# Splitting the first head's query rotation and decay into pieces and moving the rotation behind the forward state scan

A Trainium2 kernel in raw Bass, reviewed for correctness before it was run.

## The reference

~~~python
import jax, jax.numpy as jnp
from jax import lax
import numpy as np
D_MODEL = 1024
BATCH = 1
SEQ = 2048
DEPTH = 1
MIX_WIDTH = D_MODEL
RET_WIDTH = MIX_WIDTH // 2
CONV_WIDTH = MIX_WIDTH - RET_WIDTH
RET_HEADS = 4
RET_HEAD_DIM = RET_WIDTH // RET_HEADS
CHUNK = 128
CONV_KERNEL = 31
MEM_LEN = 256
XATTN_HEADS = 4
XATTN_HEAD_DIM = D_MODEL // XATTN_HEADS
D_FF = 4 * D_MODEL
ROPE_THETA = 10000.0
EPS = 1e-6
IN_COLS = 4 * RET_WIDTH + 2 * CONV_WIDTH
kernel_name = "hybrid_retention_conformer_xattn_block"
def rmsnorm(x, w):
    xf = x.astype(jnp.float32)
    y = xf * lax.rsqrt(jnp.mean(xf * xf, axis=-1, keepdims=True) + EPS)
    return (y * w.astype(jnp.float32)).astype(x.dtype)
def layernorm(x, w, b):
    xf = x.astype(jnp.float32)
    mu = jnp.mean(xf, axis=-1, keepdims=True)
    var = jnp.mean(jnp.square(xf - mu), axis=-1, keepdims=True)
    y = (xf - mu) * lax.rsqrt(var + EPS)
    return y * w.astype(jnp.float32) + b.astype(jnp.float32)
def rotary(x, positions):
    dh = x.shape[-1]
    half = dh // 2
    inv_freq = ROPE_THETA ** (-jnp.arange(half, dtype=jnp.float32) / half)
    ang = positions.astype(jnp.float32)[..., None] * inv_freq
    cos = jnp.cos(ang)[:, :, None, :]
    sin = jnp.sin(ang)[:, :, None, :]
    xf = x.astype(jnp.float32)
    x1, x2 = xf[..., :half], xf[..., half:]
    return jnp.concatenate([x1 * cos - x2 * sin, x2 * cos + x1 * sin], axis=-1)
def to_chunks(t):
    b, s, h, d = t.shape
    return t.reshape(b, s // CHUNK, CHUNK, h, d).transpose(0, 3, 1, 2, 4)
def from_chunks(t):
    b, h, nc, c, d = t.shape
    return t.transpose(0, 2, 3, 1, 4).reshape(b, nc * c, h, d)
def retention_chunkwise(q, k, v, log_gamma, include_diag):
    c = q.shape[3]
    idx = jnp.arange(c, dtype=jnp.float32)
    diff = idx[:, None] - idx[None, :]
    mask = (diff >= 0) if include_diag else (diff > 0)
    decay_in = jnp.where(mask[None], jnp.exp(log_gamma[:, None, None] * jnp.maximum(diff, 0.0)[None]), 0.0)
    scores = jnp.einsum('bhnqd,bhnkd->bhnqk', q, k) * decay_in[None, :, None]
    inner = jnp.einsum('bhnqk,bhnkd->bhnqd', scores, v)
    zeta = jnp.exp(log_gamma[:, None] * (c - 1 - idx)[None])
    chunk_kv = jnp.einsum('bhnkd,bhnke->bhnde', k * zeta[None, :, None, :, None], v)
    chunk_decay = jnp.exp(log_gamma * c)[None, :, None, None]
    def step(state, kv_n):
        return chunk_decay * state + kv_n, state
    init = jnp.zeros(chunk_kv.shape[:2] + chunk_kv.shape[3:], jnp.float32)
    _, r_prev = lax.scan(step, init, jnp.moveaxis(chunk_kv, 2, 0))
    r_prev = jnp.moveaxis(r_prev, 0, 2)
    xi = jnp.exp(log_gamma[:, None] * (idx + 1.0)[None])
    cross = jnp.einsum('bhnqd,bhnde->bhnqe', q * xi[None, :, None, :, None], r_prev)
    return inner + cross
def retention_group(proj_q, proj_k, proj_v, proj_g, positions, decay_f, decay_b, gn_w, gn_b):
    b, s, _ = proj_q.shape
    q = rotary(proj_q.reshape(b, s, RET_HEADS, RET_HEAD_DIM), positions)
    k = rotary(proj_k.reshape(b, s, RET_HEADS, RET_HEAD_DIM), positions) * (RET_HEAD_DIM ** -0.5)
    v = proj_v.reshape(b, s, RET_HEADS, RET_HEAD_DIM).astype(jnp.float32)
    lg_f = jax.nn.log_sigmoid(decay_f.astype(jnp.float32))
    lg_b = jax.nn.log_sigmoid(decay_b.astype(jnp.float32))
    y_f = from_chunks(retention_chunkwise(to_chunks(q), to_chunks(k), to_chunks(v), lg_f, True))
    y_b = from_chunks(retention_chunkwise(to_chunks(q[:, ::-1]), to_chunks(k[:, ::-1]),
                                          to_chunks(v[:, ::-1]), lg_b, False))[:, ::-1]
    y = y_f + y_b
    mu = jnp.mean(y, axis=-1, keepdims=True)
    var = jnp.mean(jnp.square(y - mu), axis=-1, keepdims=True)
    y = ((y - mu) * lax.rsqrt(var + EPS)).reshape(b, s, RET_WIDTH)
    y = y * gn_w.astype(jnp.float32) + gn_b.astype(jnp.float32)
    return (jax.nn.silu(proj_g.astype(jnp.float32)) * y).astype(proj_q.dtype)
def conformer_conv_group(proj_a, proj_b, conv_w, conv_b, ln_w, ln_b):
    u = proj_a * jax.nn.sigmoid(proj_b)
    pad = CONV_KERNEL // 2
    y = lax.conv_general_dilated(u, conv_w, window_strides=(1,), padding=((pad, pad),),
                                 dimension_numbers=('NWC', 'WIO', 'NWC'),
                                 feature_group_count=CONV_WIDTH) + conv_b
    y = layernorm(y, ln_w, ln_b)
    return jax.nn.silu(y).astype(proj_a.dtype)
def memory_cross_attention(h, m, w_q, w_kv, w_o):
    b, s, _ = h.shape
    q = (h @ w_q).reshape(b, s, XATTN_HEADS, XATTN_HEAD_DIM)
    kv = m @ w_kv
    k = kv[..., :D_MODEL].reshape(b, m.shape[1], XATTN_HEADS, XATTN_HEAD_DIM)
    v = kv[..., D_MODEL:].reshape(b, m.shape[1], XATTN_HEADS, XATTN_HEAD_DIM)
    scores = jnp.einsum('bshd,bmhd->bhsm', q.astype(jnp.float32), k.astype(jnp.float32)) * (XATTN_HEAD_DIM ** -0.5)
    p = jax.nn.softmax(scores, axis=-1)
    o = jnp.einsum('bhsm,bmhd->bshd', p, v.astype(jnp.float32)).reshape(b, s, D_MODEL)
    return o.astype(h.dtype) @ w_o
def setup_inputs(seed: int = 0) -> dict:
    key = jax.random.key(seed)
    ks = jax.random.split(key, 24)
    f32 = jnp.float32
    def nrm(k, shape, scale):
        return jax.random.normal(k, shape, f32) * scale
    def gain(k, shape):
        return 1.0 + 0.05 * jax.random.normal(k, shape, f32)
    g0 = 1.0 - 2.0 ** (-5.0 - np.arange(RET_HEADS, dtype=np.float32))
    base_logit = jnp.asarray(np.log(g0) - np.log1p(-g0), f32)
    return {
        "x": jax.random.normal(ks[0], (BATCH, SEQ, D_MODEL), f32),
        "mem": jax.random.normal(ks[1], (BATCH, MEM_LEN, D_MODEL), f32),
        "positions": jnp.broadcast_to(jnp.arange(SEQ, dtype=jnp.int32), (BATCH, SEQ)),
        "mix_norm_w": gain(ks[2], (DEPTH, D_MODEL)),
        "w_in": nrm(ks[3], (DEPTH, D_MODEL, IN_COLS), D_MODEL ** -0.5),
        "ret_decay_f": base_logit[None] + 0.1 * jax.random.normal(ks[4], (DEPTH, RET_HEADS), f32),
        "ret_decay_b": base_logit[None] + 0.1 * jax.random.normal(ks[5], (DEPTH, RET_HEADS), f32),
        "ret_gn_w": gain(ks[6], (DEPTH, RET_WIDTH)),
        "ret_gn_b": nrm(ks[7], (DEPTH, RET_WIDTH), 0.02),
        "conv_w": nrm(ks[8], (DEPTH, CONV_KERNEL, 1, CONV_WIDTH), CONV_KERNEL ** -0.5),
        "conv_b": nrm(ks[9], (DEPTH, CONV_WIDTH), 0.02),
        "conv_ln_w": gain(ks[10], (DEPTH, CONV_WIDTH)),
        "conv_ln_b": nrm(ks[11], (DEPTH, CONV_WIDTH), 0.02),
        "w_out": nrm(ks[12], (DEPTH, MIX_WIDTH, D_MODEL), MIX_WIDTH ** -0.5),
        "xattn_norm_w": gain(ks[13], (DEPTH, D_MODEL)),
        "mem_norm_w": gain(ks[14], (DEPTH, D_MODEL)),
        "w_xq": nrm(ks[15], (DEPTH, D_MODEL, D_MODEL), D_MODEL ** -0.5),
        "w_xkv": nrm(ks[16], (DEPTH, D_MODEL, 2 * D_MODEL), D_MODEL ** -0.5),
        "w_xo": nrm(ks[17], (DEPTH, D_MODEL, D_MODEL), D_MODEL ** -0.5),
        "mlp_norm_w": gain(ks[18], (DEPTH, D_MODEL)),
        "w_ff1": nrm(ks[19], (DEPTH, D_MODEL, D_FF), D_MODEL ** -0.5),
        "w_ff2": nrm(ks[20], (DEPTH, D_FF, D_MODEL), D_FF ** -0.5),
        "final_norm_w": gain(ks[21], (D_MODEL,)),
    }
def reference(x, mem, positions, mix_norm_w, w_in, ret_decay_f, ret_decay_b, ret_gn_w, ret_gn_b,
              conv_w, conv_b, conv_ln_w, conv_ln_b, w_out, xattn_norm_w, mem_norm_w,
              w_xq, w_xkv, w_xo, mlp_norm_w, w_ff1, w_ff2, final_norm_w):
    R = RET_WIDTH
    for l in range(DEPTH):
        h = rmsnorm(x, mix_norm_w[l])
        proj = h @ w_in[l]
        p_q, p_k, p_v, p_g = proj[..., :R], proj[..., R:2 * R], proj[..., 2 * R:3 * R], proj[..., 3 * R:4 * R]
        p_a = proj[..., 4 * R:4 * R + CONV_WIDTH]
        p_b = proj[..., 4 * R + CONV_WIDTH:]
        y_ret = retention_group(p_q, p_k, p_v, p_g, positions, ret_decay_f[l], ret_decay_b[l],
                                ret_gn_w[l], ret_gn_b[l])
        y_conv = conformer_conv_group(p_a, p_b, conv_w[l], conv_b[l], conv_ln_w[l], conv_ln_b[l])
        x = x + jnp.concatenate([y_ret, y_conv], axis=-1) @ w_out[l]
        x = x + memory_cross_attention(rmsnorm(x, xattn_norm_w[l]), rmsnorm(mem, mem_norm_w[l]),
                                       w_xq[l], w_xkv[l], w_xo[l])
        hm = rmsnorm(x, mlp_norm_w[l])
        x = x + jnp.square(jax.nn.relu(hm @ w_ff1[l])) @ w_ff2[l]
    return rmsnorm(x, final_norm_w)
_drawn_inputs = setup_inputs
def setup_inputs(seed=0):
    import zlib
    import numpy as np
    out = dict(_drawn_inputs(seed))
    spreads = {}
    factors = {'ret_gn_w': 2.829,
     'ret_gn_b': 7.245,
     'conv_b': 3.812,
     'conv_ln_b': 6.903,
     'xattn_norm_w': 8.0,
     'mem_norm_w': 8.0,
     'mlp_norm_w': 6.601}
    for name, (base, spread) in spreads.items():
        noise = np.random.default_rng([zlib.crc32(name.encode()), seed]).standard_normal(out[name].shape)
        drawn = base * np.exp(spread * noise) if base else spread * noise
        out[name] = __import__('jax').numpy.asarray(drawn.astype(out[name].dtype))
    for name, factor in factors.items():
        out[name] = (out[name] * factor).astype(out[name].dtype)
    return out
~~~

## The kernel before

This version passed the check below.

Parts that the change does not touch are left out, as marked.

~~~python
from contextlib import ExitStack
import numpy as np
import concourse.bass as bass
from concourse import mybir
F32 = mybir.dt.float32
F32R = mybir.dt.float32r
I32 = mybir.dt.int32
ALU = mybir.AluOpType
ACT = mybir.ActivationFunctionType
AX = mybir.AxisListType
P = 128
ROPE_THETA = 10000.0
EPS = 1e-6
MAGIC = 1.5 * 2.0 ** 23
TWO_PI_PARTS = (6.28125, 0.0019340515136718750, 1.2556440196931362e-06)
def build(nc, x, mem, positions, mix_norm_w, w_in, ret_decay_f, ret_decay_b, ret_gn_w, ret_gn_b,
          conv_w, conv_b, conv_ln_w, conv_ln_b, w_out, xattn_norm_w, mem_norm_w,
          w_xq, w_xkv, w_xo, mlp_norm_w, w_ff1, w_ff2, final_norm_w, rope_freq, out):
    S, D = x.shape[1], x.shape[2]
    M = mem.shape[1]
    KT = D // P
    NC = 512
    NS = S // NC
    HALF = S // 2
    NH = HALF // NC
    R = ret_gn_w.shape[1]
    CW = conv_b.shape[1]
    CT = CW // P
    TAPS = conv_w.shape[1]
    PAD = TAPS // 2
    HEADS = ret_decay_f.shape[1]
    HD = R // HEADS
    CH = S // P
    XH = 4
    XHD = D // XH
    FF = w_ff1.shape[2]
    FG = FF // D
    KSCALE = float(HD) ** -0.5
    XSCALE = float(XHD) ** -0.5
    assert HD == P and CT == HEADS == XH == NS == 4 and KT == 8 and NH == 2 and M == 2 * P and TAPS == 31
    COL = {"q": 0, "k": 4, "v": 8, "g": 12, "a": 16, "b": 20}
    ORDER = ["b0", "b1", "V0", "b2", "b3", "a0", "a1", "V1", "a2", "a3", "q0", "q1", "O0", "q2", "q3",
             "k0", "k1", "O1", "k2", "k3", "v0", "v1", "K0", "T0", "v2", "M0", "v3",
             "g0", "g1", "K1", "T1", "g2", "M1", "g3"]
    GI, GP = {}, 0
# ... lines 46 to 48 left out
    SLOT = {"b": 0, "V0": 1, "a": 1, "V1": 0, "q": 0, "O0": 1, "k": 1, "O1": 0, "v": 0, "K0": 1, "Q0": 1, "g": 1, "K1": 0, "Q1": 0}
    NTH = {name: [m for m in SLOT if SLOT[m] == s].index(name) for name, s in SLOT.items()}
    FILLS = 7
    SPLIT = {name: i for i, name in enumerate(m for m in SLOT if m[0] != "Q")}
    BP = len(SPLIT)
    PB = GP // 4
    G_HALF0 = HEADS * GP
    G_XO = NH * KT
    G_FF = G_XO + NH * KT
    G_PER_HALF = G_FF + FG * 2 * NH * KT
    J_HALF0 = HEADS * BP
    J_FF = KT
    J_PER_HALF = J_FF + FG * 2 * KT
    H_XO, H_FF = 16, 32
    H_PER_HALF = H_FF + FG * 16
    Q_PER_HALF = 48
    S_FIRST = ((0, 0), (0, 1), (1, 0), (1, 1))
    N_FIRST = ((0, 0), (1, 0), (0, 1), (1, 1))
    proj_d = nc.dram_tensor("proj_d", [16, P, S], F32).ap()
    conv_d = nc.dram_tensor("conv_d", [CT, P, S], F32).ap()
    y_d = nc.dram_tensor("y_d", [KT, P, S], F32).ap()
    wqk_d = nc.dram_tensor("wqk_d", [XH, 2, P, KT, M], F32).ap()
    vwo_d = nc.dram_tensor("vwo_d", [2, KT, P, D], F32).ap()
    tab_d = nc.dram_tensor("tab_d", [2, P, S], F32).ap()
    es = ExitStack()
    with es:
        def sem(name):
            return es.enter_context(nc.semaphore(name))
        def alloc(stack, name, shape, dt):
            return stack.enter_context(nc.sbuf_tensor(name, shape, dt))
# ... lines 79 to 100 left out
        V_MIX, V_MEM, V_XN, V_MLP, V_FIN, V_CB, V_LNW, V_LNB, V_GNW, V_GNB = 0, 8, 16, 24, 32, 40, 44, 48, 52, 56
        ps = es.enter_context(nc.psum_tensor("ps", [P, 8, NC], F32))
# ... lines 103 to 159 left out
        with ExitStack() as s3:
# ... lines 161 to 178 left out
            Y_ORDER = [0, 1, 2, 4, 5, 6, 7, 3]
            Y_AT = [0, 1, 2, 4, 3, 7, 6, 5]
            DOWN = (3, 2, 1, 0)
            TURNS = ((3, 2, 1, 0),) * (HEADS - 1) + ((0, 1, 2, 3),)
            REGION = ((wrr, wb), (whi, wlo))
# ... lines 184 to 188 left out
        w_hi = sem("w_hi")
        w_ready = sem("w_ready")
        mm_done = sem("mm_done")
        bank_free = sem("bank_free")
        proj_free = [sem(f"proj_free{b}") for b in range(4)]
        x_in = [[sem(f"x_in{u}{t}") for t in range(4)] for u in range(2)]
        mem_in = sem("mem_in")
        x_sq, x_rt, x_rc = sem("x_sq"), sem("x_rt"), sem("x_rc")
        x_sc = sem("x_sc")
        xt_mm, hi0, xt_free = sem("xt_mm"), sem("hi0"), sem("xt_free")
        pad_ok = sem("pad_ok")
        conv_step, acc_st = sem("conv_step"), sem("acc_st")
        st_st = [sem(f"st_st{n}") for n in range(NS)]
        kv_hi = sem("kv_hi")
        wt_hi, o_mm, m_mm = sem("wt_hi"), sem("o_mm"), sem("m_mm")
        pre_hi, pre_lo = sem("pre_hi"), sem("pre_lo")
        pre_st = [sem("pre_st0"), sem("pre_st1")]
        G0 = 4
        DEC_LIN = 10 + HEADS
        DEC_EXP = 2 + 4 * HEADS
        def released(eng, g):
            eng.wait_ge(bank_free, g + 1 + G0)
        def bank_left(eng, c, item, extra=0):
            g = GI[item] + extra
            eng.wait_ge(proj_free[g % 4], PB * c + g // 4 + 1)
        def wait_alone(eng, which, value):
            eng.wait_ge(which, value)
            eng.sem_inc(passed, 1)
        def leave_phase(eng):
            eng.drain().then_inc(phase, 1)
        def end_phase(eng, n):
            leave_phase(eng)
            eng.wait_ge(phase, 5 * n)
        def start_at_one(eng, *semaphores):
            for which in semaphores:
                eng.sem_inc(which, 1)
        block = es.enter_context(nc.Block())
        l_q, l_qs, l_k, l_ks, l_v, l_g = (sem(n) for n in ("l_q", "l_qs", "l_k", "l_ks", "l_v", "l_g"))
        tab_in, tab, tab_sin, tab_st = (sem(n) for n in ("tab_in", "tab", "tab_sin", "tab_st"))
        dec_in, iot, dec_dve, dec_act = (sem(n) for n in ("dec_in", "iot", "dec_dve", "dec_act"))
        l_sin, l_cos, dpos, dlin, zero_st = sem("l_sin"), sem("l_cos"), sem("dpos"), sem("dlin"), sem("zero_st")
        p_qs, p_ks, p_qc, p_kc, p_qf = sem("p_qs"), sem("p_ks"), sem("p_qc"), sem("p_kc"), sem("p_qf")
        r_q, r_k, q_rot, k_rot = sem("r_q"), sem("r_k"), sem("q_rotd"), sem("k_rotd")
        kt_mm, vt_mm, kt_ev, vt_ev = sem("kt_mm"), sem("vt_mm"), sem("kt_ev"), sem("vt_ev")
        v2, v_sum, v_cen = sem("v2"), sem("v_sum"), sem("v_cen")
        kvf_mm, kvb_mm, f_scan, b_scan = sem("kvf_mm"), sem("kvb_mm"), sem("f_scan"), sem("b_scan")
        s_mm, s_ev, y_mm, y_sq = sem("s_mm"), sem("s_ev"), sem("y_mm"), sem("y_sq")
        y_red, y_std, y_rc, y_nrm, yt_mm = sem("y_red"), sem("y_std"), sem("y_rc"), sem("y_nrm"), sem("yt_mm")
        y_aff, y_out, y_st = sem("y_aff"), sem("y_out"), sem("y_st")
        c_in = [sem("c_in0"), sem("c_in1")]
        c_me, c_cen, c_sq, c_va, c_std, c_rc, c_mul, c_out, c_st = (
            sem(n) for n in ("c_me", "c_cen", "c_sq", "c_va", "c_std", "c_rc", "c_mul", "c_out", "c_st"))
        y_in = [sem(f"y_in{k}") for k in range(KT)]
        xs_in = [sem("xs_in0"), sem("xs_in1")]
        xr_mm, xr_cp = sem("xr_mm"), sem("xr_cp")
        ysp_hi, ysp_lo = sem("ysp_hi"), sem("ysp_lo")
        hi_done, lo_done, z_up = sem("hi_done"), sem("lo_done"), sem("z_up")
        sq_done, ss_zero, ss_done = sem("sq_done"), sem("ss_zero"), sem("ss_done")
        n_mm, n_sq, n_rc = sem("n_mm"), sem("n_sq"), sem("n_rc")
        tok_rc = sem("tok_rc")
        qk_in = [sem("qk_in0"), sem("qk_in1")]
# ... lines 250 to 255 left out
        def _(sp):
# ... lines 257 to 259 left out
            def load_x(n):
                for t in range(4):
                    at = n * NC + t * P
                    sp.dma_start(xt[:, n % 2, t, :], x[0, at:at + P, :]).then_inc(x_in[n % 2][t], 16)
            load_x(0)
            def columns(slot, src):
# ... lines 266 to 306 left out
            sp.dma_start(freq[:, :], rope_freq).then_inc(tab_in, 16)
            sp.dma_start(dec[:, 0, :], ret_decay_f[0:1, :].to_broadcast([P, HEADS])).then_inc(dec_in, 16)
            sp.dma_start(dec[:, 1, :], ret_decay_b[0:1, :].to_broadcast([P, HEADS])).then_inc(dec_in, 16)
            sp.wait_ge(xt_mm, KT)
            load_x(2)
# ... lines 312 to 329 left out
            def load_q(h):
                sp.dma_start(qb_[:, :], proj_d[h]).then_inc(l_q, 16)
                sp.dma_start(qsb[0:H2, :], proj_d[h, H2:P]).then_inc(l_qs, 16)
                sp.dma_start(qsb[H2:P, :], proj_d[h, 0:H2]).then_inc(l_qs, 16)
            def load_g(h):
                sp.dma_start(gb[:, :], proj_d[12 + h]).then_inc(l_g, 16)
# ... lines 336 to 345 left out
            sp.dma_start(sin_t[:, :], tab_d[0]).then_inc(l_sin, 16)
            sp.dma_start(cos_t[:, :], tab_d[1]).then_inc(l_cos, 16)
            sp.wait_ge(conv_step, 1 + TAPS * HEADS)
            load_k(0)
# ... lines 350 to 363 left out
            sp.wait_ge(phase, 5 * 1)
            sp.wait_ge(k_rot, 1)
            load_k(1)
            load_ks(1)
            sp.wait_ge(vt_mm, 4)
            load_v(1)
            sp.wait_ge(q_rot, 1)
            load_q(1)
            load_g(0)
# ... lines 373 to 375 left out
            for h in range(HEADS):
                if h + 2 < HEADS:
                    sp.wait_ge(k_rot, h + 2)
                    load_k(h + 2)
                    load_ks(h + 2)
                    sp.wait_ge(q_rot, h + 2)
                    load_q(h + 2)
                    sp.wait_ge(vt_mm, 4 * (h + 2))
                    load_v(h + 2)
                if h + 1 == HEADS:
                    sp.wait_ge(q_rot, HEADS)
                    sp.wait_ge(y_st, 16 * (HEADS - 1))
                    for k in Y_ORDER[:KT - 1]:
# ... lines 389 to 392 left out
                        if k == 7:
                            sp.wait_ge(y_mm, 4 * HEADS)
                        sp.dma_start(y_stage[:, Y_AT[k], :, :].rearrange("p a b -> p (a b)"), y_d[k, :, 0:HALF]).then_inc(y_in[k], 16)
                sp.wait_ge(y_out, 4 * (h + 1))
                n = NH if h + 1 == HEADS else 0
# ... lines 398 to 408 left out
            for h in range(2):
                J = J_HALF0 + J_PER_HALF * h
# ... lines 411 to 422 left out
                G = G_HALF0 + G_PER_HALF * h
                def load_keys(hh):
                    for part in range(2):
                        sp.dma_start(REGION[hh % 2][part][:, :, :, :].rearrange("p s k m -> p (s k m)").bitcast(F32),
                                     wqk_d[hh, part].rearrange("p k m -> p (k m)")).then_inc(qk_in[hh % 2], 16)
                def load_values(i, s):
                    for part in range(2):
# ... lines 430 to 459 left out
        def _(pool):
# ... lines 461 to 469 left out
            def split_weights(j, full, slot, used, which=mm_done):
                pool.wait_ge(w_full[slot], full)
                if used is not None:
                    wait_alone(pool, which, used)
                pool.tensor_scalar(whi[:, slot, :, :], wraw[:, slot, :, :], 1.0, 0.0, ALU.mult, ALU.add).then_inc(w_hi, 1)
                pool.wait_ge(w_hi, j + 1)
                pool.tensor_tensor(wlo[:, slot, :, :], wraw[:, slot, :, :], whi[:, slot, :, :],
# ... lines 477 to 502 left out
            with pool.Fori(1, HEADS) as c:
                proj_split(c, "b", 1 + 2 * c, m_mm)
                proj_split(c, "V0", done(c - 1, "g3"))
                proj_splits(c)
            leave_phase(pool)
            def swapped_k(h):
                pool.wait_ge(l_ks, 32 * h + 32)
                pool.tensor_tensor(ksb[:, :], ksb[:, :], sin_t[:, :], ALU.mult).then_inc(p_ks, 1)
            def swapped_q(h):
                pool.wait_ge(l_qs, 32 * h + 32)
                pool.tensor_tensor(qsb[:, :], qsb[:, :], sin_t[:, :], ALU.mult).then_inc(p_qs, 1)
            def straight_k(h):
                pool.wait_ge(l_k, 16 * h + 16)
                pool.tensor_tensor(kb_[:, :], kb_[:, :], cos_t[:, :], ALU.mult).then_inc(p_kc, 1)
            def straight_q(h):
                pool.wait_ge(l_q, 16 * h + 16)
                pool.tensor_tensor(qb_[:, :], qb_[:, :], cos_t[:, :], ALU.mult).then_inc(p_qc, 1)
            def decayed_q(h):
                pool.wait_ge(q_rot, h + 1)
                pool.wait_ge(dec_act, DEC_EXP + 2 * h + 2)
                if h:
                    pool.wait_ge(y_mm, 4 * h)
                for dst, xi in ((q_f, xi_f), (q_b, xi_b)):
                    pool.tensor_tensor(dst[:, :].rearrange("p (c q) -> p c q", q=P),
                                       q_rot_b[:, :].rearrange("p (c q) -> p c q", q=P),
                                       xi[:, bass.ds(h, 1), :].to_broadcast([P, CH, P]), ALU.mult).then_inc(p_qf, 1)
            def gated(h):
                for j, i in enumerate(TURNS[h]):
                    if j == 0:
                        pool.wait_ge(l_g, 16 * h + 16)
                    pool.wait_ge(y_aff, 4 * h + j + 1)
                    dst = y_stage[:, Y_AT[HEADS - 1], i, :] if h == HEADS - 1 and i < NH else y_b[:, i, :]
                    pool.tensor_tensor(dst, y_b[:, i, :], gb[:, i * NC:(i + 1) * NC], ALU.mult).then_inc(y_out, 1)
            pool.wait_ge(l_sin, 16)
            swapped_k(0)
            pool.wait_ge(l_cos, 16)
            straight_k(0)
            pool.wait_ge(mm_done, G_HALF0)
            pool.wait_ge(bank_free, G_HALF0 + G0)
            pool.iota(io_s[:, 0, :], pattern=[[1, P]], base=1, channel_multiplier=0,
                      allow_small_or_imprecise_dtypes=True).then_inc(iot, 1)
            pool.iota(io_s[:, 1, :], pattern=[[-1, P]], base=P, channel_multiplier=0,
                      allow_small_or_imprecise_dtypes=True).then_inc(iot, 1)
            swapped_q(0)
# ... lines 547 to 564 left out
            for h in range(2):
                J = J_HALF0 + J_PER_HALF * h
                G = G_HALF0 + G_PER_HALF * h
                L = 16 * FILLS * HEADS + 16 * (J_PER_HALF // 2) * h + 16
# ... lines 569 to 584 left out
        def _(pe):
# ... lines 586 to 606 left out
            pe.wait_ge(vec_ok, 2)
            def turn_x(n, at, scaled):
                pe.wait_ge(x_sc, scaled)
                for k in range(KT):
                    if at + k >= 4:
                        pe.wait_ge(xt_free, at + k - 3)
                    for t in range(4):
                        tr = pe.transpose(ps[:, 4 + k % 4, t * P:(t + 1) * P], xt[:, n % 2, t, k * P:(k + 1) * P], ident[:, :])
# ... lines 615 to 721 left out
            def key_tokens(h):
                pe.wait_ge(k_rot, h + 1)
                for j in range(4):
                    if h and j >= 2:
# ... lines 726 to 731 left out
                pe.wait_ge(v2, 2 * h + 1)
                pe.wait_ge(kt_ev, 4 * h + 4)
                for i in range(4):
                    if h and i == 3:
                        pe.wait_ge(c_mul, CT * h)
                    for c in range(4):
                        cc = 4 * i + c
                        last = pe.matmul(ps[:, i, c * P:(c + 1) * P], k_tok[:, cc, :], v_f[:, cc, :], start=True, stop=True)
                    last.then_inc(kvf_mm, 1)
                pe.wait_ge(v2, 2 * h + 2)
                for j, i in enumerate(DOWN):
                    if h:
                        pe.wait_ge(y_aff, 4 * (h - 1) + j + 1)
                    for c in range(4):
                        cc = 4 * i + c
                        last = pe.matmul(ps[:, 4 + i, c * P:(c + 1) * P], k_tok[:, cc, :], v_b[:, cc, :], start=True, stop=True)
                    last.then_inc(kvb_mm, 1)
            def scores_in(h):
                pe.wait_ge(q_rot, h + 1)
                pe.wait_ge(f_scan, 15 * h + 15)
                for i in DOWN:
                    for c in range(4):
                        cc = 4 * i + c
                        last = pe.matmul(ps[:, i, c * P:(c + 1) * P], k_rot_b[:, cc * P:(cc + 1) * P],
                                         q_rot_b[:, cc * P:(cc + 1) * P], start=True, stop=True)
                    last.then_inc(s_mm, 1)
            def retained(h, j):
                i = DOWN[j]
                pe.wait_ge(p_qf, 2 * h + 2)
                pe.wait_ge(s_ev, 4 * h + j + 1)
                pe.wait_ge(b_scan, 15 * h + min(4 * j + 4, 15))
                for c in range(4):
                    cc = 4 * i + c
                    o = ps[:, 4 + i, c * P:(c + 1) * P]
                    pe.matmul(o, sT[:, cc, :], v_tok[:, cc, :], start=True, stop=False)
                    pe.matmul(o, q_f[:, cc * P:(cc + 1) * P], st_f[:, cc, :], start=False, stop=False)
                    last = pe.matmul(o, q_b[:, cc * P:(cc + 1) * P], st_b[:, cc, :], start=False, stop=True)
                last.then_inc(y_mm, 1)
            def conv_means(h):
                pe.wait_ge(c_in[h % 2], 16 * (h // 2) + 16)
                for c in range(CT):
                    last = pe.matmul(ps[:, 3, :], mean_mat[:, :], cvs[h % 2][:, c, :], start=(c == 0), stop=(c == CT - 1))
                last.then_inc(c_me, 1)
            def conv_vars(h):
                pe.wait_ge(c_cen, CT * h + CT)
                for c in range(CT):
                    pe.wait_ge(c_sq, CT * h + c + 1)
# ... lines 779 to 834 left out
            for h in range(2):
                G = G_HALF0 + G_PER_HALF * h
                J = J_HALF0 + J_PER_HALF * h
                H = H_PER_HALF * h
# ... lines 839 to 997 left out
        def _(act):
            start_at_one(act, tab_st, acc_st, o_mm, m_mm, *pre_st, *st_st)
            at = 0
            for v in (mix_norm_w, mem_norm_w, xattn_norm_w, mlp_norm_w, final_norm_w.rearrange("(a n) -> a n", a=1),
                      conv_b, conv_ln_w, conv_ln_b, ret_gn_w, ret_gn_b):
                n = v.shape[1] // P
                act.dma_start(vrow[at:at + n, :], v.rearrange("a (k p) -> (a k) p", p=P)).then_inc(vec_in, 16)
                at += n
            act.dma_start(trow[0:TAPS * CT, :], conv_w.rearrange("a t b (c p) -> (a t b c) p", p=P)).then_inc(vec_in, 16)
# ... lines 1007 to 1015 left out
            def root(first, last, count):
                act.wait_ge(x_sq, count)
                act.activation(rx[:, first:last], ssx[:, first:last], ACT.Sqrt, bias=eps[:, :], scale=1.0 / D).then_inc(x_rt, 1)
            def high_x(n, at, ahead=None):
                for k in range(KT):
                    act.wait_ge(xt_mm, at + k + 1)
                    act.activation(xhi[:, k, n, :], ps[:, 4 + k % 4, :], ACT.Copy, scale=vec[:, V_MIX + k:V_MIX + k + 1]).then_inc(hi0, 1)
                    if ahead is not None and k % 2 == 1:
# ... lines 1024 to 1047 left out
            with act.Fori(0, HEADS) as c:
                def evacuated(name, n):
                    g = GI[f"{name}{n}"]
                    act.wait_ge(mm_done, GP * c + g + 1)
                    return ps[:, g % 4, :], proj_free[g % 4]
                def store(name, tile, *chunks):
                    for n in chunks:
                        if name == "q":
# ... lines 1056 to 1062 left out
                def decays():
                    for d in range(2):
                        act.activation(zeta[:, d, bass.ds(c, 1)], io_c[:, d:d + 1], ACT.Exp, bias=log_k,
                                       scale=lg[:, 5, d, bass.ds(c, 1)]).then_inc(dec_act, 1)
                    act.activation(gch[:, :, bass.ds(c, 1)], lg[:, 5, :, bass.ds(c, 1)], ACT.Exp, scale=float(P)).then_inc(dec_act, 1)
                    act.activation(dmask[:, bass.ds(c, 1), :], dmask[:, bass.ds(c, 1), :], ACT.Exp, bias=log_k).then_inc(dec_act, 1)
                def centre_values():
                    act.wait_ge(w_full[0], 16 * FILLS * c + 16 * NTH["v"] + 16)
# ... lines 1071 to 1077 left out
                def gate(n):
                    act.wait_ge(st_st[n], 1 + 64 * c)
                    src, left = evacuated("b", n)
                    act.activation(st[:, n, :], src, ACT.Sigmoid).then_inc(left, 1)
                def high(name, dst):
                    g = GI[name]
                    act.wait_ge(mm_done, GP * c + g + 1)
                    act.activation(dst, ps[:, g % 4, 0:M], ACT.Copy).then_inc(kv_hi, 1)
                def query_high(r):
                    slot, g = SLOT[f"Q{r}"], GI[f"T{r}"]
                    for half in range(2):
                        act.wait_ge(mm_done, GP * c + g + half + 1)
                        act.activation(whi[:, slot, 4 * half:4 * half + 4, :].rearrange("p k m -> p (k m)"),
                                       ps[:, (g + half) % 4, :], ACT.Copy).then_inc(wt_hi, 1)
                def made_high(m):
                    act.wait_ge(pre_st[m % 2], 1 + 64 * c + 16 * (m // 2))
# ... lines 1094 to 1261 left out
            for h in range(2):
                G = G_HALF0 + G_PER_HALF * h
                H = H_PER_HALF * h
                Q = Q_PER_HALF * h
                def residual(i, u, hb, qb, norm, order=S_FIRST, half=None):
                    for idx, (s, n) in enumerate(order):
                        e = 4 * i + idx
                        if half is not None:
                            wait_alone(act, xr_mm, 16 * half + e + 1)
                            act.activation(res[:, 2 * i + s, n, :], ps[:, 4 + idx, :], ACT.Copy).then_inc(xr_cp, 1)
                        released(act, u + e)
                        act.activation(bhi[:, 2 * i + s, n, :], res[:, 2 * i + s, n, :], ACT.Copy,
                                       scale=vec[:, bass.ds(norm + 2 * i + s, 1)]).then_inc(hi_done, 1)
                        wait_alone(act, ss_done, qb + e + 1)
                        act.activation(sq[:, idx % 2, :], res[:, 2 * i + s, n, :], ACT.Square).then_inc(sq_done, 1)
# ... lines 1277 to 1314 left out
                if h == 0:
                    act.wait_ge(mm_done, G + G_FF + 32 * (FG - 1) + 16)
                    for k in Y_ORDER:
                        act.dma_start(y_stage[:, Y_AT[k], :, :].rearrange("p a b -> p (a b)"), y_d[k, :, HALF:S]).then_inc(y_in[k], 16)
                else:
                    act.wait_ge(mm_done, G + G_FF + 32 * (FG - 1) + 16)
                def finished(e, m, n):
                    released(act, G + G_FF + 32 * (FG - 1) + 16 + e)
                    wait_alone(act, ss_done, Q + 32 + e + 1)
                    act.activation(sq[:, e % 2 if isinstance(e, int) else n, :], res[:, m, n, :], ACT.Square).then_inc(sq_done, 1)
                    act.activation(zfin[:, m, n, :], res[:, m, n, :], ACT.Copy, scale=vec[:, bass.ds(V_FIN + m, 1)]).then_inc(zf, 1)
                def final_root(n, bank):
                    act.wait_ge(n_mm, 6 if h == 0 else 6 * h + 4 + n + 1)
                    act.activation(rt[:, 4 * n:4 * n + 4], ps[:, bank, 4 * n:4 * n + 4], ACT.Sqrt, bias=eps[:, :], scale=P / D).then_inc(n_sq, 1)
                def final_rows(n, *tiles):
                    act.wait_ge(n_rc, 6 * h + 4 + n + 1)
                    for t in tiles:
# ... lines 1332 to 1339 left out
                        at = h * HALF + n * NC + t * P
                        act.dma_start(out[0, at:at + P, :], rows[:, t % 2, :]).then_inc(f_st[t % 2], 16)
                with act.Fori(0, KT // 2 - 1) as i:
                    for s in range(2):
# ... lines 1344 to 1365 left out
        def _(dve):
# ... lines 1367 to 1374 left out
            def scale_x(n, which):
# ... lines 1376 to 1378 left out
                for t in range(4):
                    dve.tensor_scalar(xt[:, n % 2, t, :], xt[:, n % 2, t, :], rx[:, 4 * n + t:4 * n + t + 1], None, ALU.mult).then_inc(x_sc, 1)
            def low_x(n, at):
                for k in range(KT):
                    dve.wait_ge(hi0, at + k + 1)
                    dve.scalar_tensor_tensor(out=xlo[:, k, n, :], in0=ps[:, 4 + k % 4, :], scalar=vec[:, V_MIX + k:V_MIX + k + 1],
                                             in1=xhi[:, k, n, :], op0=ALU.mult, op1=ALU.subtract).then_inc(xt_free, 1)
# ... lines 1386 to 1426 left out
            with dve.Fori(0, HEADS) as c:
# ... lines 1428 to 1437 left out
                def query_low(r):
                    slot, g = SLOT[f"Q{r}"], GI[f"T{r}"]
                    for half in range(2):
                        cut = slice(4 * half, 4 * half + 4)
                        dve.wait_ge(wt_hi, 4 * c + 2 * r + half + 1)
                        dve.tensor_tensor(wlo[:, slot, cut, :].rearrange("p k m -> p (k m)"), ps[:, (g + half) % 4, :],
                                          whi[:, slot, cut, :].rearrange("p k m -> p (k m)"), ALU.subtract).then_inc(proj_free[(g + half) % 4], 1)
                def made_low(m):
                    dve.wait_ge(pre_hi, 8 * c + m + 1)
# ... lines 1447 to 1489 left out
                taps_of(18, 21)
                low("K0", 2, khl[:, 0])
                query_low(0)
                taps_of(21, TAPS)
                low("K1", 3, khl[:, 1])
                query_low(1)
                for m in range(4, 8):
                    made_low(m)
            dve.sem_inc(bank_free, G_HALF0 + G0)
            leave_phase(dve)
            def rotate_k(h):
                dve.wait_ge(p_kc, h + 1)
                if h == 0:
                    dve.wait_ge(mm_done, G_HALF0)
                else:
                    dve.wait_ge(s_mm, 4 * h)
                dve.wait_ge(p_ks, h + 1)
                dve.tensor_tensor(k_rot_b[:, :], kb_[:, :], ksb[:, :], ALU.add).then_inc(k_rot, 1)
            def rotate_q(h):
                if h == 0:
                    dve.wait_ge(l_q, 16)
                    dve.wait_ge(l_cos, 16)
                    dve.tensor_tensor(qb_[:, :], qb_[:, :], cos_t[:, :], ALU.mult).then_inc(r_q, 1)
                    dve.wait_ge(r_q, 1)
                else:
                    dve.wait_ge(p_qc, h)
                    dve.wait_ge(p_qf, 2 * h)
                dve.wait_ge(p_qs, h + 1)
                dve.tensor_tensor(q_rot_b[:, :], qb_[:, :], qsb[:, :], ALU.add).then_inc(q_rot, 1)
            def forward_scan(h):
                if h:
                    dve.wait_ge(y_mm, 4 * h)
                for c in range(CH - 1):
                    if c % 4 == 0:
                        dve.wait_ge(kvf_mm, 4 * h + c // 4 + 1)
                    dve.wait_ge(f_scan, 15 * h + c)
                    dve.scalar_tensor_tensor(out=st_f[:, c + 1, :], in0=st_f[:, c, :], scalar=gch[:, 0, h:h + 1],
                                             in1=ps[:, c // 4, (c % 4) * P:(c % 4 + 1) * P],
                                             op0=ALU.mult, op1=ALU.add).then_inc(f_scan, 1)
            def backward_scan(h, j):
                dve.wait_ge(kvb_mm, 4 * h + j + 1)
                for m in range(4 * j, min(4 * j + 4, CH - 1)):
                    c = CH - 1 - m
                    dve.wait_ge(b_scan, 15 * h + m)
                    dve.scalar_tensor_tensor(out=st_b[:, c - 1, :], in0=st_b[:, c, :], scalar=gch[:, 1, h:h + 1],
                                             in1=ps[:, 4 + c // 4, (c % 4) * P:(c % 4 + 1) * P],
                                             op0=ALU.mult, op1=ALU.add).then_inc(b_scan, 1)
            def masked_scores(h, j):
                i = DOWN[j]
                dve.wait_ge(s_mm, 4 * h + j + 1)
                dve.tensor_tensor(sT[:, 4 * i:4 * i + 4, :], ps[:, i, :].rearrange("p (c q) -> p c q", c=4),
                                  dmask[:, h, :].unsqueeze(1).to_broadcast([P, 4, P]), ALU.mult).then_inc(s_ev, 1)
            def square_sums(h, j):
                i = DOWN[j]
                dve.wait_ge(y_sq, 4 * h + j + 1)
                dve.tensor_reduce(yv[:, 4 * i:4 * i + 4], w1[:, j % 2, :].rearrange("p (c e) -> p c e", c=4), AX.X, ALU.add).then_inc(y_red, 1)
            def normalised(h):
                dve.wait_ge(y_std, h + 1)
                dve.reciprocal(yr[:, :], yr[:, :]).then_inc(y_rc, 1)
                dve.wait_ge(y_rc, h + 1)
                for i in TURNS[h]:
                    dve.tensor_tensor(yn[:, 4 * i:4 * i + 4, :], ps[:, 4 + i, :].rearrange("p (c e) -> p c e", c=4),
                                      yr[:, 4 * i:4 * i + 4].unsqueeze(2).to_broadcast([P, 4, P]), ALU.mult).then_inc(y_nrm, 1)
            def conv_centre(h):
                dve.wait_ge(c_me, h + 1)
                for c in range(CT):
                    dve.scalar_tensor_tensor(out=cvs[h % 2][:, c, :], in0=ps[:, 3, :], scalar=-float(P) / CW, in1=cvs[h % 2][:, c, :],
                                             op0=ALU.mult, op1=ALU.add).then_inc(c_cen, 1)
            def conv_recip(h):
                dve.wait_ge(c_std, h + 1)
                dve.reciprocal(ps[:, 3, :], cr[:, :]).then_inc(c_rc, 1)
            def conv_norm(h):
                dve.wait_ge(c_rc, h + 1)
                for c in range(CT):
                    dve.tensor_tensor(cvs[h % 2][:, c, :], cvs[h % 2][:, c, :], ps[:, 3, :], ALU.mult).then_inc(c_mul, 1)
            def split_low(h, tiles):
                for k in tiles:
                    dve.wait_ge(ysp_hi, KT * h + Y_ORDER.index(k) + 1)
                    dve.tensor_tensor(alo[:, k, :, :], y_stage[:, Y_AT[k], :, :], ahi[:, k, :, :], ALU.subtract).then_inc(ysp_lo, 1)
            rotate_k(0)
            dve.memset(st_f[:, 0, :], 0.0).then_inc(zero_st, 1)
            dve.memset(st_b[:, CH - 1, :], 0.0).then_inc(zero_st, 1)
            rotate_q(0)
            dve.wait_ge(dec_act, DEC_EXP)
            dve.wait_ge(zero_st, 2)
            for h in range(HEADS):
                last = h + 1 == HEADS
                forward_scan(h)
                for j in range(4):
                    backward_scan(h, j)
                    masked_scores(h, j)
                square_sums(h, 0)
                if last:
                    split_low(0, [0, 1, 2])
                else:
                    rotate_k(h + 1)
                square_sums(h, 1)
                conv_centre(h)
                square_sums(h, 2)
                square_sums(h, 3)
                if not last:
                    rotate_q(h + 1)
                if last:
                    split_low(0, [4])
                normalised(h)
                if last:
                    split_low(0, [5, 6, 7])
# ... lines 1597 to 1603 left out
            for h in range(2):
                G = G_HALF0 + G_PER_HALF * h
                H = H_PER_HALF * h
                Q = Q_PER_HALF * h
                def residual(i, g, hb, qb, norm, order=S_FIRST, half=None):
                    for idx, (s, n) in enumerate(order):
                        e = 4 * i + idx
                        m = 2 * i + s
                        dve.wait_ge(mm_done, g + e + 1)
                        if half is not None:
                            wait_alone(dve, xr_cp, 16 * half + e + 1)
                        dve.tensor_tensor(res[:, m, n, :], ps[:, idx, :], res[:, m, n, :], ALU.add).then_inc(bank_free, 1)
                        dve.wait_ge(hi_done, hb + e + 1)
                        dve.scalar_tensor_tensor(out=blo[:, m, n, :], in0=res[:, m, n, :], scalar=vec[:, bass.ds(norm + m, 1)],
                                                 in1=bhi[:, m, n, :], op0=ALU.mult, op1=ALU.subtract).then_inc(lo_done, 1)
                        dve.wait_ge(sq_done, qb + e + 1)
                        dve.wait_ge(ss_done, qb + e + 1 + (order is N_FIRST and idx % 2))
                        dve.tensor_tensor(ssq[:, n, :], ssq[:, n, :], sq[:, idx % 2, :], ALU.add).then_inc(ss_done, 1)
                def norm_recip(count):
                    for n in range(NH):
# ... lines 1624 to 1688 left out
                def add_hidden(g):
                    with dve.Fori(0, KT // 2) as i:
                        for s in range(2):
                            for n in range(NH):
# ... lines 1693 to 1695 left out
                                dve.wait_ge(mm_done, gg + 1)
                                dve.tensor_tensor(res[:, m, n, :], ps[:, 2 * s + n, :], res[:, m, n, :], ALU.add).then_inc(bank_free, 1)
                def last_hidden(e, m, n, bank, again):
                    gg = G + G_FF + 32 * (FG - 1) + 16 + e
                    dve.wait_ge(mm_done, gg + 1)
                    dve.tensor_tensor(res[:, m, n, :], ps[:, bank, :], res[:, m, n, :], ALU.add).then_inc(bank_free, 1)
                    dve.wait_ge(sq_done, Q + 32 + e + 1)
                    dve.wait_ge(ss_done, Q + 32 + e + 1 + again)
                    dve.tensor_tensor(ssq[:, n, :], ssq[:, n, :], sq[:, e % 2 if isinstance(e, int) else n, :], ALU.add).then_inc(ss_done, 1)
                def final_recip(n):
                    dve.wait_ge(n_sq, 6 * h + 4 + n + 1)
# ... lines 1707 to 1742 left out
_INS = ['x', 'mem', 'positions', 'mix_norm_w', 'w_in', 'ret_decay_f', 'ret_decay_b', 'ret_gn_w', 'ret_gn_b',
        'conv_w', 'conv_b', 'conv_ln_w', 'conv_ln_b', 'w_out', 'xattn_norm_w', 'mem_norm_w',
        'w_xq', 'w_xkv', 'w_xo', 'mlp_norm_w', 'w_ff1', 'w_ff2', 'final_norm_w']
def kernel(**inputs):
# ... lines 1747 to 1750 left out
    for name in _INS:
        a = np.ascontiguousarray(inputs[name])
        arrays[f"in_{name}"] = a
        args.append(nc.dram_tensor(f"in_{name}", a.shape, mybir.dt.from_np(a.dtype), kind="ExternalInput").ap())
# ... lines 1755 to 1757 left out
    args.append(nc.dram_tensor("rope_freq", (2 * half, 1), F32, kind="ExternalInput").ap())
    out = nc.dram_tensor("out", (1, 2048, 1024), F32, kind="ExternalOutput").ap()
# ... lines 1760 to 1763 left out
~~~

## The change

The change shortens the path to the first head's retention. VectorE now starts `forward_scan(0)` without first adding the rotated query halves, and `rotate_q0` follows in two column halves, upper half first. Scores and decayed queries for head 0 start as soon as their columns exist: `scores_in(0)` waits on a new semaphore `q_rot_up`, and GpSimd produces `q_f` and `q_b` in four 512-column parts in the `DOWN` order that `retained` consumes. Later heads keep one instruction per direction, with `decays_done` restating the counts of `p_qf`.

~~~diff
--- before.py
+++ after.py
@@ -203,8 +203,10 @@
         wt_hi, o_mm, m_mm = sem("wt_hi"), sem("o_mm"), sem("m_mm")
         pre_hi, pre_lo = sem("pre_hi"), sem("pre_lo")
         pre_st = [sem("pre_st0"), sem("pre_st1")]
         G0 = 4
+        def decays_done(h, j=3):
+            return 2 * j + 2 if h == 0 else 8 + 2 * h
         DEC_LIN = 10 + HEADS
         DEC_EXP = 2 + 4 * HEADS
         def released(eng, g):
             eng.wait_ge(bank_free, g + 1 + G0)
@@ -227,9 +229,9 @@
         tab_in, tab, tab_sin, tab_st = (sem(n) for n in ("tab_in", "tab", "tab_sin", "tab_st"))
         dec_in, iot, dec_dve, dec_act = (sem(n) for n in ("dec_in", "iot", "dec_dve", "dec_act"))
         l_sin, l_cos, dpos, dlin, zero_st = sem("l_sin"), sem("l_cos"), sem("dpos"), sem("dlin"), sem("zero_st")
         p_qs, p_ks, p_qc, p_kc, p_qf = sem("p_qs"), sem("p_ks"), sem("p_qc"), sem("p_kc"), sem("p_qf")
-        r_q, r_k, q_rot, k_rot = sem("r_q"), sem("r_k"), sem("q_rotd"), sem("k_rotd")
+        r_q, r_k, q_rot, k_rot, q_rot_up = sem("r_q"), sem("r_k"), sem("q_rotd"), sem("k_rotd"), sem("q_rot_up")
         kt_mm, vt_mm, kt_ev, vt_ev = sem("kt_mm"), sem("vt_mm"), sem("kt_ev"), sem("vt_ev")
         v2, v_sum, v_cen = sem("v2"), sem("v_sum"), sem("v_cen")
         kvf_mm, kvb_mm, f_scan, b_scan = sem("kvf_mm"), sem("kvb_mm"), sem("f_scan"), sem("b_scan")
         s_mm, s_ev, y_mm, y_sq = sem("s_mm"), sem("s_ev"), sem("y_mm"), sem("y_sq")
@@ -517,16 +519,22 @@
             def straight_q(h):
                 pool.wait_ge(l_q, 16 * h + 16)
                 pool.tensor_tensor(qb_[:, :], qb_[:, :], cos_t[:, :], ALU.mult).then_inc(p_qc, 1)
             def decayed_q(h):
-                pool.wait_ge(q_rot, h + 1)
+                if h:
+                    pool.wait_ge(q_rot, h + 1)
                 pool.wait_ge(dec_act, DEC_EXP + 2 * h + 2)
                 if h:
                     pool.wait_ge(y_mm, 4 * h)
-                for dst, xi in ((q_f, xi_f), (q_b, xi_b)):
-                    pool.tensor_tensor(dst[:, :].rearrange("p (c q) -> p c q", q=P),
-                                       q_rot_b[:, :].rearrange("p (c q) -> p c q", q=P),
-                                       xi[:, bass.ds(h, 1), :].to_broadcast([P, CH, P]), ALU.mult).then_inc(p_qf, 1)
+                for part in DOWN if h == 0 else (None,):
+                    at = slice(0, S) if part is None else slice(part * NC, (part + 1) * NC)
+                    chunks = (at.stop - at.start) // P
+                    for dst, xi in ((q_f, xi_f), (q_b, xi_b)):
+                        if part is not None:
+                            pool.wait_ge(q_rot_up, 1 if part >= 2 else 2)
+                        pool.tensor_tensor(dst[:, at].rearrange("p (c q) -> p c q", q=P),
+                                           q_rot_b[:, at].rearrange("p (c q) -> p c q", q=P),
+                                           xi[:, bass.ds(h, 1), :].to_broadcast([P, chunks, P]), ALU.mult).then_inc(p_qf, 1)
             def gated(h):
                 for j, i in enumerate(TURNS[h]):
                     if j == 0:
                         pool.wait_ge(l_g, 16 * h + 16)
@@ -746,19 +754,22 @@
                         cc = 4 * i + c
                         last = pe.matmul(ps[:, 4 + i, c * P:(c + 1) * P], k_tok[:, cc, :], v_b[:, cc, :], start=True, stop=True)
                     last.then_inc(kvb_mm, 1)
             def scores_in(h):
-                pe.wait_ge(q_rot, h + 1)
+                if h:
+                    pe.wait_ge(q_rot, h + 1)
                 pe.wait_ge(f_scan, 15 * h + 15)
                 for i in DOWN:
+                    if h == 0:
+                        pe.wait_ge(q_rot_up, 1 if i >= 2 else 2)
                     for c in range(4):
                         cc = 4 * i + c
                         last = pe.matmul(ps[:, i, c * P:(c + 1) * P], k_rot_b[:, cc * P:(cc + 1) * P],
                                          q_rot_b[:, cc * P:(cc + 1) * P], start=True, stop=True)
                     last.then_inc(s_mm, 1)
             def retained(h, j):
                 i = DOWN[j]
-                pe.wait_ge(p_qf, 2 * h + 2)
+                pe.wait_ge(p_qf, decays_done(h, j))
                 pe.wait_ge(s_ev, 4 * h + j + 1)
                 pe.wait_ge(b_scan, 15 * h + min(4 * j + 4, 15))
                 for c in range(4):
                     cc = 4 * i + c
@@ -1504,17 +1515,23 @@
                 else:
                     dve.wait_ge(s_mm, 4 * h)
                 dve.wait_ge(p_ks, h + 1)
                 dve.tensor_tensor(k_rot_b[:, :], kb_[:, :], ksb[:, :], ALU.add).then_inc(k_rot, 1)
+            def straight_q0():
+                dve.wait_ge(l_q, 16)
+                dve.wait_ge(l_cos, 16)
+                dve.tensor_tensor(qb_[:, :], qb_[:, :], cos_t[:, :], ALU.mult).then_inc(r_q, 1)
+            def rotate_q0():
+                dve.wait_ge(r_q, 1)
+                dve.wait_ge(p_qs, 1)
+                for half in range(2):
+                    at = slice((1 - half) * HALF, (2 - half) * HALF)
+                    dve.tensor_tensor(q_rot_b[:, at], qb_[:, at], qsb[:, at], ALU.add).then_inc(q_rot_up, 1)
+                dve.wait_ge(q_rot_up, 2)
+                dve.sem_inc(q_rot, 1)
             def rotate_q(h):
-                if h == 0:
-                    dve.wait_ge(l_q, 16)
-                    dve.wait_ge(l_cos, 16)
-                    dve.tensor_tensor(qb_[:, :], qb_[:, :], cos_t[:, :], ALU.mult).then_inc(r_q, 1)
-                    dve.wait_ge(r_q, 1)
-                else:
-                    dve.wait_ge(p_qc, h)
-                    dve.wait_ge(p_qf, 2 * h)
+                dve.wait_ge(p_qc, h)
+                dve.wait_ge(p_qf, decays_done(h - 1))
                 dve.wait_ge(p_qs, h + 1)
                 dve.tensor_tensor(q_rot_b[:, :], qb_[:, :], qsb[:, :], ALU.add).then_inc(q_rot, 1)
             def forward_scan(h):
                 if h:
@@ -1568,14 +1585,16 @@
                     dve.tensor_tensor(alo[:, k, :, :], y_stage[:, Y_AT[k], :, :], ahi[:, k, :, :], ALU.subtract).then_inc(ysp_lo, 1)
             rotate_k(0)
             dve.memset(st_f[:, 0, :], 0.0).then_inc(zero_st, 1)
             dve.memset(st_b[:, CH - 1, :], 0.0).then_inc(zero_st, 1)
-            rotate_q(0)
+            straight_q0()
             dve.wait_ge(dec_act, DEC_EXP)
             dve.wait_ge(zero_st, 2)
             for h in range(HEADS):
                 last = h + 1 == HEADS
                 forward_scan(h)
+                if h == 0:
+                    rotate_q0()
                 for j in range(4):
                     backward_scan(h, j)
                     masked_scores(h, j)
                 square_sums(h, 0)
~~~

## The check

The check is the build for the chip, then a run in the instruction-level simulator with its race detector on. The run must end, and the outputs must be finite and agree with the reference within bounds. The ways it can end:

A. it passes
B. a data race: two accesses to the same memory (SBUF, PSUM or DRAM) that nothing orders, a PSUM bank conflict among them
C. a semaphore race: a wait that different increments can meet, or an increment or clear that is not ordered with a wait and can change what the wait sees
D. deadlock or hang: instructions wait on each other for ever, whether the build finds the cycle, the simulator stops, or the run times out
E. NaN or inf turns up in an output or on the way
F. wrong values: finite, but they differ from the reference by more than the check allows
G. a read of memory that was never written or still holds another tile's data, or an access out of bounds
H. the build refuses the kernel: no space, an operand or instruction that the hardware rules do not allow, or a check of the builder such as low-precision accumulation
I. the chip stops the program with an error

## The review, before the run

**Deadlock, the main risk.** `q_rot` reaching 1 now depends on `forward_scan(0)`.
- The scan needs `dec_act`, `zero_st` and `kvf_mm`. `kvf_mm` needs `v2`, `kt_ev` and, through `key_tokens(0)`, `k_rot`. `rotate_k(0)` still runs first on VectorE.
- Those who wait for the query are `scores_in(0)`, `decayed_q(0)` and SP's `load_q(1)` and `load_g(0)`. `scores_in` already waited for `f_scan` 15, so it never preceded the scan.
- That is well past the scan.
- `rotate_q0` needs `p_qs` 1. `swapped_q(0)` gives it, and that stands before the elided GpSimd tail and needs no rotated query.
- VectorE then meets `masked_scores(0, 0)`, which needs `s_mm` 1. That needs `q_rot_up` 1, issued earlier on VectorE. No cycle appears.

**Least trust.** The elided GpSimd and ScalarE orders deserve the least trust. A cycle would need `v2` or `kt_ev` of head 0 to sit behind `decayed_q(0)` or `load_g(0)` on some engine. None of the GpSimd helpers shown makes `v2`. A stale literal count of `p_qf` in unseen code would also hurt, but every visible consumer was converted.

**`q_rot_up`.** VectorE increments it twice, in program order. `half` 0 covers `slice(HALF, 2 * HALF)`, columns 1024 to 2047, which are parts 2 and 3. `half` 1 covers 0 to 1023. The waits `1 if part >= 2 else 2` and `1 if i >= 2 else 2` match. While VectorE writes the lower half, TensorE and GpSimd read only upper columns.

**`q_rot`.** `dve.sem_inc(q_rot, 1)` follows `dve.wait_ge(q_rot_up, 2)`, so both adds have landed before SP's `load_q(1)` overwrites `qb_` and `qsb`. The next increment, in `rotate_q(1)`, waits for `p_qc` 1. That comes from `straight_q(1)`, which needs `load_q(1)`, which waits for `q_rot` 1. The two increments are therefore ordered.

**`p_qf`.** Head 0 makes 4 parts × 2 = 8 increments and later heads 2 each, giving 8, 10, 12 and 14.
- `decays_done(0, j)` gives 2, 4, 6, 8 for parts 3, 2, 1, 0, the order of `DOWN` and of `retained`.
- For h = 1, 2, 3 it gives 10, 12, 14.
- `rotate_q(1)` waits for `decays_done(0)` = 8, and `rotate_q(2)` for 10. Both are correct.
- Each wait of `retained(0, j)` covers both `q_f` and `q_b` of its part, and TensorE reads exactly columns `4 * i * P` onward.

**Reuse of `q_rot_b`.** Before `rotate_q(1)` writes it, GpSimd's reads are closed by `p_qf` 8. TensorE's reads are closed by `s_mm` 4, which VectorE saw in `masked_scores(0, 3)`. `rotate_q0`'s own writes are closed by `q_rot_up` 2.

**Reuse of `q_f` and `q_b`.** For h ≥ 1, `pool.wait_ge(y_mm, 4 * h)` remains. Head 0 is the first write of this phase, and GpSimd has already waited for `mm_done` and `bank_free`.

**Same-engine hazard.** The Trainium skill's VectorE page says back-to-back instructions do not make a read after a write safe without a semaphore. `straight_q0` writes `qb_`, and `rotate_q0` waits for `r_q` 1 before reading it. GpSimd's write of `qsb` is covered by `p_qs` 1.

**Lifetimes.** `qb_` and `qsb` live longer, and their only visible overwriters are gated by `q_rot`. `q_rot_b`, `q_f` and `q_b` begin later than before, so no earlier owner is exposed.

**PSUM.** Banks and their owners are unchanged. Scores still enter banks 0 to 3 only after the whole forward scan.

**Shapes and build.** Each part is 512 columns, `chunks` is 4, and the broadcast becomes `[P, 4, P]`. For h > 0 the slice is 0 to S, as before. `DOWN` and `HALF` are in scope, and `for part in DOWN if h == 0 else (None,)` parses as intended. One more semaphore is small against 256, the count on the core, of which some are reserved.

**Numerics.** The same products and sums are computed over smaller spans, so the values are unchanged.

Chances: A 88%, B 3%, C 2%, D 4%, E 0.5%, F 1%, G 0.5%, H 1%, I 0%.

Forecast: A.

## The result

The version passed the check. It also gave the right result on a Trainium2 chip.

## Which parts matter

Each of these was run through the same check:

- the change without its part at lines 750 to 760 (from `pe.wait_ge(q_rot, h + 1)`) of the kernel before: failed with a data race ("RaceCondition: Single-core race (core 0) / READ(q_f) without proper synchronization with prior op WRITE(q_f) which is Pool instruction #119, but this READ is only synchronized with Pool instructions through #118. / Prior Instruction I-944 :  PL TensorTensor wait:S[q_rot_up]>=1 out=[dt.float32@q_f_set+1024:[[2048, 128], [1, 512]]] in=[dt.float32@q_rot_set+1024:[[2048, 128], [1, 512]], dt.float32@xi_f_set:[[512, 128], [0, 4], [1, 128]]] op=AluOpType.mult  update:S[p_qf]++1")

## Why

The change replaces one instruction per direction for head 0 by pieces. Each consumer of those pieces then needs a count that covers its piece.

**Decayed queries, `q_f` and `q_b`.**
- GpSimd writes them for head 0 in the order `for part in DOWN`, that is parts 3, 2, 1, 0. Each part takes two instructions, and each ends in `.then_inc(p_qf, 1)`. Parts 3, 2, 1, 0 are therefore complete at 2, 4, 6 and 8.
- TensorE's `retained` takes `i = DOWN[j]` and waits `pe.wait_ge(p_qf, decays_done(h, j))`. For head 0 this gives `2 * j + 2`, again 2, 4, 6, 8 in the same order.
- For later heads `8 + 2 * h` gives 10, 12 and 14. These are the totals after two more increments per head.

The run with the TensorE part left out decides this place. With the old `2 * h + 2`, every `retained(0, j)` waits for only 2. The tool names a write to `q_f_set+1024` with 512 columns that waits for `q_rot_up` of at least 1. Column 1024 is 2 × 512, so this is part 2, the third head-0 write counted in GpSimd's order.

The tool says that the read is synchronized through Pool #118 and that the write is #119. That fits a wait for 2, which covers the two writes of part 3 and nothing after them. Part 2 is read by `retained(0, 1)`.

The old count still named a real value of the semaphore, but it now meant a quarter of the head's work. The same part also carries the new waits of `scores_in`. Without it `scores_in` waits for `q_rot`, which is later and safe, so that run says nothing about the `q_rot_up` thresholds of `scores_in`.

**Rotated query, `q_rot_b`.** `rotate_q0` writes columns 1024 to 2047 first, since `half` 0 gives `slice(HALF, 2 * HALF)`. Parts 3 and 2 need one increment of `q_rot_up`, and parts 1 and 0 need two. Both readers use `1 if ... >= 2 else 2`. Writing the halves in the other order while keeping these thresholds would let TensorE and GpSimd read columns not yet written (not run).

**Source buffers `qb_` and `qsb`.** SP reloads them after `sp.wait_ge(q_rot, 1)`. That increment is now a bare `dve.sem_inc(q_rot, 1)`, with no instruction whose completion fires it. The preceding `dve.wait_ge(q_rot_up, 2)` makes it mean that both adds have finished. Without that wait the reload could overlap the adds (not run).

**Order between engines.**
- VectorE runs `forward_scan(0)`, then `rotate_q0()`, then `masked_scores(0, 0)`.
- TensorE's `scores_in(0)` already waited for `f_scan` 15 before any score.
- The rotation therefore moves behind something that the scores had to wait for anyway, and it precedes the first VectorE wait on `s_mm`. Placed after `masked_scores(0, 0)`, VectorE would wait for scores that wait for the rotation (not run).

**Next head.** `rotate_q(1)` waits for `decays_done(0)`, which is 8, before it overwrites `q_rot_b`. Whether a smaller count would have failed is not settled. VectorE has by then passed `square_sums(0, 3)`, whose producer is in elided code and may already follow all of head 0's products.

The pass covers the elided orders as a whole. The GpSimd and VectorE parts of the change were not run alone.

## On a chip

The result states that this version was also right on a Trainium2 chip, so what the simulator pass left open on real timing is answered only for what was run there. The ordering rests on the semaphore waits in the code and on each engine's program order. The bare `sem_inc` is the place to watch: the Trainium skill's PSUM page says that a sequencer-only increment can fire while an earlier engine instruction is still in flight, and `dve.wait_ge(q_rot_up, 2)` closes that here.

## The review in hindsight

The forecast was right. The deciding step was the `p_qf` count: "`decays_done(0, j)` gives 2, 4, 6, 8 for parts 3, 2, 1, 0, the order of `DOWN` and of `retained`", followed by 10, 12, 14 for the later heads. The run without the TensorE part fails where that arithmetic says a smaller count would, on `q_f` columns 1024 to 1535.

The review also found the `wait_ge(q_rot_up, 2)` in front of the bare increment and gave the reason for it. It saw that `scores_in` never preceded the scan, one of the steps by which it found no cycle in the visible code.

One small weakness is "One more semaphore is small against 256". The semaphores already in use were not counted, so that line closed a build question by assumption.

## What to carry to other kernels

When one instruction is split into pieces that each increment the same semaphore, recompute every wait on that semaphore, later trips included. An old threshold is still reached, but it now stands for a fraction of the data, and the result can be a race rather than a hang. Check that the producer walks the pieces in the order the consumer's thresholds assume. Where a bare semaphore increment replaces one attached to an engine instruction, look for a wait on that work's completion just before it.
